# A change to a kernel

A Trainium2 kernel in Tile for eight cores. Each change is traced through the code before it is run; then its result is given, and at the end why.

## The inputs

From the reference program:

~~~python
D_MODEL = 1024
BATCH = 1
SEQ = 1024
DEPTH = 1
GM_WIDTH = D_MODEL
GM_GROUPS = 8
GM_GROUP_DIM = GM_WIDTH // GM_GROUPS
GM_CHUNK = 128
SSM_D_INNER = 2 * D_MODEL
SSM_HEAD_DIM = 64
SSM_HEADS = SSM_D_INNER // SSM_HEAD_DIM
SSM_GROUPS = 8
SSM_HEADS_PER_GROUP = SSM_HEADS // SSM_GROUPS
SSM_STATE = 128
SSM_CONV = 4
SSM_CHUNK = 128
SSM_CONV_DIM = SSM_D_INNER + 2 * SSM_GROUPS * SSM_STATE
N_BRANCH = 2
SPLITS = (
    GM_WIDTH,
    2 * GM_WIDTH,
    3 * GM_WIDTH,
    3 * GM_WIDTH + SSM_D_INNER,
    3 * GM_WIDTH + SSM_D_INNER + SSM_CONV_DIM,
    3 * GM_WIDTH + SSM_D_INNER + SSM_CONV_DIM + SSM_HEADS,
    3 * GM_WIDTH + SSM_D_INNER + SSM_CONV_DIM + SSM_HEADS + D_MODEL,
)
N_IN = 3 * GM_WIDTH + SSM_D_INNER + SSM_CONV_DIM + SSM_HEADS + N_BRANCH * D_MODEL
EPS = 1e-6
kernel_name = "hybrid_gmlp_ssd_gated_merge"
_drawn_inputs = setup_float32
def setup_float32(seed: int = 0) -> dict:
    key = jax.random.key(0)
    ks = jax.random.split(key, 24)
    nrm = jax.random.normal
    L, D = DEPTH, D_MODEL
    dt0 = jnp.exp(jax.random.uniform(ks[10], (L, SSM_HEADS), minval=np.log(1e-3), maxval=np.log(1e-1)))
    return {
        "x": nrm(ks[0], (BATCH, SEQ, D), jnp.float32),
        "c": nrm(ks[1], (BATCH, D), jnp.float32),
        "ada_w": nrm(ks[2], (L, D, 3 * D), jnp.float32) * D ** -0.5,
        "ada_b": 0.01 * nrm(ks[3], (L, 3 * D), jnp.float32),
        "norm_w": 1.0 + 0.1 * nrm(ks[4], (L, D), jnp.float32),
        "w_in": nrm(ks[5], (L, D, N_IN), jnp.float32) * D ** -0.5,
        "gm_ln_w": 1.0 + 0.1 * nrm(ks[6], (L, GM_WIDTH), jnp.float32),
        "gm_ln_b": 0.01 * nrm(ks[7], (L, GM_WIDTH), jnp.float32),
        "gm_ws": nrm(ks[8], (L, GM_GROUPS, GM_CHUNK, GM_CHUNK), jnp.float32) * GM_CHUNK ** -0.5,
        "gm_bs": 1.0 + 0.1 * nrm(ks[9], (L, GM_GROUPS, GM_CHUNK), jnp.float32),
        "conv_w": nrm(ks[11], (L, SSM_CONV, SSM_CONV_DIM), jnp.float32) * SSM_CONV ** -0.5,
        "conv_b": 0.01 * nrm(ks[12], (L, SSM_CONV_DIM), jnp.float32),
        "dt_bias": dt0 + jnp.log(-jnp.expm1(-dt0)),
        "a_log": jnp.log(jax.random.uniform(ks[13], (L, SSM_HEADS), minval=1.0, maxval=16.0)),
        "d_skip": 1.0 + 0.1 * nrm(ks[14], (L, SSM_HEADS), jnp.float32),
        "ssm_norm_w": 1.0 + 0.1 * nrm(ks[15], (L, SSM_D_INNER), jnp.float32),
        "w_proj_a": nrm(ks[16], (L, GM_WIDTH, D), jnp.float32) * GM_WIDTH ** -0.5,
        "w_proj_b": nrm(ks[17], (L, SSM_D_INNER, D), jnp.float32) * SSM_D_INNER ** -0.5,
        "w_out": nrm(ks[18], (L, D, D), jnp.float32) * D ** -0.5,
        "final_norm_w": 1.0 + 0.1 * nrm(ks[19], (D,), jnp.float32),
    }
def setup_float32(seed=0):
    import zlib
    import numpy as np
    out = dict(_drawn_inputs(seed))
    spreads = {}
    factors = {'ada_b': 5.493,
     'gm_ln_w': 3.422,
     'gm_ln_b': 39.527,
     'conv_b': 24.003,
     'd_skip': 20.294,
     'gm_bs': 2.72}
    for name, (base, spread) in spreads.items():
        noise = np.random.default_rng([zlib.crc32(name.encode()), seed]).standard_normal(out[name].shape)
        drawn = base * np.exp(spread * noise) if base else spread * noise
        out[name] = __import__('jax').numpy.asarray(drawn.astype(out[name].dtype))
    for name, factor in factors.items():
        out[name] = (out[name] * factor).astype(out[name].dtype)
    return out
def setup_inputs():
    return {k: jnp.asarray(v).astype(jnp.bfloat16) for k, v in setup_float32(0).items()}
~~~

## The kernel

This version passes the check below. Parts that the changes do not touch are left out, as marked.

~~~python
import concourse.bass as bass
import concourse.tile as tile
from concourse import mybir
from concourse.libnrt import PhysicalAddress, get_dma_mask_from_physical, logical_to_physical_core_id
from concourse.masks import make_identity
A = mybir.AluOpType
F = mybir.ActivationFunctionType
bf = mybir.dt.bfloat16
f32 = mybir.dt.float32
def chip_core(arm, r):
    phys = logical_to_physical_core_id(arm.logical - arm.logical % 8 + r, arm.node_id_4)
    return PhysicalAddress.from_phys(phys, node_id=arm.node_id_4)
GRP = [list(range(8))]
R8 = ("core_a", "core_b", "hbm")
EPS = 1e-6
def input_shard_spec():
    return {
        "x": (None, R8, None),
        "gm_ln_w": (None, R8),
        "gm_ln_b": (None, R8),
        "gm_ws": (None, R8, None, None),
        "gm_bs": (None, R8, None),
        "dt_bias": (None, R8),
        "a_log": (None, R8),
        "d_skip": (None, R8),
        "ssm_norm_w": (None, R8),
    }
def kernel(tc, ins, outs):
    nc = tc.nc
    V, S, T, P = nc.vector, nc.scalar, nc.tensor, nc.gpsimd
    nc_allow = nc.allow_low_precision("bf16 operands, fp32 accumulation") if hasattr(nc, "allow_low_precision") else None
    x = ins["x"][0]
    w_in = ins["w_in"][0]
    out = outs[0][0]
    SY = nc.sync
    ET = mybir.EngineType
    ENG = {ET.PE, ET.Activation, ET.DVE, ET.Pool, ET.SP}
    def after(late, early, why):
        tc.add_manual_dep(late.ins, early.ins.name, mybir.DependencyInfo(mybir.DependencyClass.Sync, mybir.DependencyReason.DATA), reason=why)
    with tc.sbuf_pool(name="sb", bufs=1) as sb, tc.sbuf_pool(name="wk", bufs=2) as wk, tc.psum_pool(name="mmp", bufs=4) as mmp, tc.manual_schedule(engines=ENG):
        cn = sb.tile([16, 128], bf, name="cn")
        dtb = sb.tile([128, 3, 4], bf, name="dtb")
        xown = sb.tile([128, 1024], bf, name="xown")
        SY.dma_start(out=cn[0:8, :], in_=ins["c"][0].rearrange("(k p) -> k p", p=128))
        S.dma_start(out=dtb[:, 1, :], in_=ins["a_log"][:].to_broadcast([128, 4]))
        S.dma_start(out=xown[:], in_=x)
        S.dma_start(out=cn[8:16, :], in_=ins["norm_w"][0].rearrange("(k p) -> k p", p=128))
        pid = SY.partition_id()
        w_v = w_in.rearrange("(k p) c -> p k c", p=128)
        ada_v = ins["ada_w"][0].rearrange("(k p) n -> p k n", p=128)
        ada = sb.tile([128, 8, 384], bf, name="ada", tag="ada")
        adab = sb.tile([1, 384], bf, name="adab")
        SY.dma_start(out=ada[:, :, 0:256], in_=ada_v[:, :, bass.ds(pid * 256, 256)])
        SY.dma_start(out=adab[:, 0:256], in_=ins["ada_b"][:, bass.ds(pid * 256, 256)])
        w_xbc = sb.tile([128, 8, 512], bf, name="w_xbc", tag="wx")
        def wload(tile_ap, base, mul):
            return SY.dma_start(out=tile_ap, in_=w_v[:, :, bass.ds(pid * mul + base, tile_ap.shape[-1])])
        wload(w_xbc[:, :, 384:512], 8192, 128)
        wload(w_xbc[:, :, 256:384], 7168, 128)
        w_tok = sb.tile([128, 8, 388], bf, name="w_tok")
        w_cm = sb.tile([128, 4, 8, 128], bf, name="w_cm")
        warm = sb.tile([128, 512], bf, name="warm")
        V.memset(warm[:], 0.0)
        ident = sb.tile([128, 128], bf, name="ident")
        make_identity(nc, ident[:])
        id8 = sb.tile([8, 8], f32, name="id8")
        make_identity(nc, id8[:])
        mhalf = sb.tile([128, 8], f32, name="mhalf")
        P.memset(mhalf[:], -0.5)
        xbc = sb.tile([128, 4, 3 + 1024], bf, name="xbc", tag="xbc")
        P.memset(xbc[:, :, 0:3], 0.0)
        ones = sb.tile([128, 128], bf, name="ones")
        P.memset(ones[:], 1.0)
        U = sb.tile([128, 128], bf, name="U")
        P.affine_select(out=U[:], in_=ones[:], pattern=[[1, 128]], compare_op=A.is_ge, fill=0.0, base=0, channel_multiplier=-1)
        L = sb.tile([128, 128], bf, name="L")
        P.affine_select(out=L[:], in_=ones[:], pattern=[[-1, 128]], compare_op=A.is_gt, fill=0.0, base=0, channel_multiplier=1)
        hT = sb.tile([128, 4, 8, 2, 128], bf, name="hT", tag="big2")
        hown = sb.tile([128, 4, 2, 128], bf, name="hown")
        def ht(k, lo, hi):
            return hT[:, k // 2, lo:hi, k % 2, :]
        cvo = sb.tile([128, 4, 1024], bf, name="cvo")
        szt = sb.tile([128, 8, 256], bf, name="szt")
        vg = sb.tile([128, 8, 128], bf, name="vg", tag="vg")
        gu = sb.tile([128, 1024], bf, name="gu", tag="gux")
        ug = sb.tile([128, 1024], bf, name="ug")
        SA = sb.tile([128, 8, 1, 128], bf, name="SA")
        S1 = sb.tile([128, 8, 2, 128], bf, name="S1")
        S2 = sb.tile([128, 8, 2, 128], bf, name="S2")
        def mm(shape=(128, 512), dt_=f32):
            return mmp.tile(list(shape), dt_, name="mm")
        def rsq_a(src, scale, bias, n):
            tmp = wk.tile([128, 8], f32, name="rsq")
            V.tensor_scalar(tmp[:, 0:n], src, scale, bias, A.mult, A.add)
            return tmp
        def rsq_b(dst, tmp, n):
            P.tensor_tensor(dst, tmp[:, 0:n], mhalf[:, 0:n], A.pow)
        def gather(dst, src, pat):
            with tc.collective(replica_groups=GRP, shared_outs=[dst], sems=1) as cc:
                inc = cc.remote_dma_broadcast_einops(dst, src, remote_sem=cc.sems[0], repeat=pat)
                cc.wait_inc(cc.sems[0], inc, acquire=[dst])
        def a2a(dst, src):
            with tc.collective(replica_groups=GRP, shared_outs=[dst], sems=1) as cc:
                inc = cc.remote_dma_broadcast_einops(dst.rearrange("p r a t -> p r (a t)"), src.rearrange("p r a t -> p r (a t)"), remote_sem=cc.sems[0], rearrange="R P S F -> S P R F")
                cc.wait_inc(cc.sems[0], inc, acquire=[dst])
        def warmup(n):
            ps = mm()
            for _ in range(n):
                T.matmul(ps[:], lhsT=warm[:, 0:128], rhs=warm[:], start=True, stop=True)
        mrow = sb.tile([1, 256], f32, name="mrow")
        mall = sb.tile([8, 256], f32, name="mall")
        ccm = tc.collective(replica_groups=GRP, shared_outs=[mall[:], hT[:]], sems=5)
        cc = ccm.__enter__()
        aneg = sb.tile([128, 4], f32, name="aneg")
        S.activation(aneg[:], dtb[:, 1, :], F.Exp)
        warmup(6)
        cnp = mm((128, 1024), bf)
        T.transpose(cnp[:, 0:16], cn[:], ident[0:16, 0:16])
        cs = sb.tile([128, 8], bf, name="cs")
        S.activation(cs[:], cnp[:, 0:8], F.Silu)
        ss = sb.tile([128, 1], f32, name="ss")
        rst = sb.tile([128, 1], f32, name="rst")
        junk = wk.tile([128, 1024], bf, name="junkd", bufs=1)
        V.scalar_tensor_tensor(junk[:], xown[:], 1.0, xown[:], A.mult, A.mult, accum_out=ss[:])
        rsq_b(rst[:], rsq_a(ss[:], 1.0 / 1024, EPS, 1), 1)
        normw = sb.tile([128, 8], f32, name="normw")
        V.tensor_copy(normw[:], cnp[:, 8:16])
        xn = wk.tile([128, 1024], bf, name="xsn")
        V.tensor_scalar(xn[:], xown[:], rst[:], None, A.mult)
        warmup(3)
        mps = mm()
        for k in range(8):
            T.matmul(mps[0:1, 0:256], lhsT=cs[:, k:k + 1], rhs=ada[:, k, 0:256], start=(k == 0), stop=(k == 7))
        mr = V.tensor_tensor(mrow[:], mps[0:1, 0:256], adab[:, 0:256], A.add)
        inc = cc.remote_dma_broadcast_einops(mall[:], mrow[:], remote_sem=cc.sems[0], repeat="R p f -> S (R p) f")
        cc.wait_inc(cc.sems[0], inc, acquire=[mall[:]])
        pac = tc.psum_pool(name="pa", bufs=1)
        pa = pac.__enter__()
        xps = [pa.tile([128, 4, 128], bf, name=f"xps{q}") for q in range(2)]
        for k in range(8):
            T.transpose(xps[k % 2][:, k // 2, :], xn[:, k * 128:(k + 1) * 128], ident[:])
        warmup(3)
        mtp = pa.tile([128, 16], f32, name="mtp")
        for j in range(2):
            T.transpose(mtp[:, j:16:2], mall[:, j * 128:(j + 1) * 128], id8[:])
        warmup(10)
        amul = sb.tile([128, 8], f32, name="amul")
        shf = sb.tile([128, 8], f32, name="shf")
        V.scalar_tensor_tensor(amul[:], mtp[:, 8:16], 1.0, normw[:], A.add, A.mult)
        V.tensor_copy(shf[:], mtp[:, 0:8])
        incs = []
        for k in range(8):
            o, i = hown[:, k // 2, k % 2, :], xps[k % 2][:, k // 2, :]
            if k % 2:
                he = V.tensor_scalar(o, i, amul[:, k:k + 1], shf[:, k:k + 1], A.mult, A.add)
                p = k // 2
                incs.append(cc.remote_dma_broadcast_einops(hT[:, p].rearrange("p r a t -> p r (a t)"), hown[:, p].rearrange("p a t -> p (a t)"), remote_sem=cc.sems[1 + p], repeat="R p f -> S p R f"))
            else:
                S.activation(o, i, F.Identity, scale=amul[:, k:k + 1], bias=shf[:, k:k + 1])
        cwb = sb.tile([128, 4, 5], bf, name="cwb")
        cw_v = ins["conv_w"][0].rearrange("t c -> c t")
        cb_v = ins["conv_b"][:].rearrange("o c -> c o")
        def cwload(i):
            base, mul = ((0, 256), (128, 256), (2048, 128), (3072, 128))[i]
            a = SY.dma_start(out=cwb[:, i, 0:4], in_=cw_v[bass.ds(pid * mul + base, 128), :])
            SY.dma_start(out=cwb[:, i, 4:5], in_=cb_v[bass.ds(pid * mul + base, 128), :])
            return a
        ld = wload(w_xbc[:, :, 0:256], 5120, 256)
        after(ld, mr, "modulation row goes out first")
        after(cwload(3), he, "the normalized rows go out first")
        for i in (2, 0, 1):
            cwload(i)
        wload(w_tok[:, :, 384:388], 9216, 4)
        wload(w_tok[:, :, 256:384], 1024, 128)
        wload(w_cm[:, 0], 0, 128)
        for i, n in ((0, "dt_bias"), (2, "d_skip")):
            SY.dma_start(out=dtb[:, i, :], in_=ins[n][:].to_broadcast([128, 4]))
        wload(w_cm[:, 1], 2048, 128)
        gws = sb.tile([128, 128], bf, name="gws")
        SY.dma_start(out=gws[:], in_=ins["gm_ws"][0, 0])
        gbs = sb.tile([2, 128], bf, name="gbs")
        P.memset(gbs[:], 0.0)
        SY.dma_start(out=gbs[0:1, :], in_=ins["gm_bs"][0])
        onb = sb.tile([2, 128], bf, name="onb")
        P.memset(onb[:], 1.0)
        SY.dma_start(out=onb[1:2, :], in_=ins["gm_ln_b"][:])
        sel = sb.tile([128, 2], bf, name="sel")
        P.memset(sel[:], 1.0)
        P.memset(sel[:, 0:1], 0.0)
        lnwb = sb.tile([128, 128], bf, name="lnwb")
        SY.dma_start(out=lnwb[:], in_=ins["gm_ln_w"][:].to_broadcast([128, 128]))
# ... lines 192 to 194 left out
        SY.dma_start(out=ada[:, :, 256:384], in_=ada_v[:, :, bass.ds(pid * 128 + 2048, 128)])
        SY.dma_start(out=adab[:, 256:384], in_=ins["ada_b"][:, bass.ds(pid * 128 + 2048, 128)])
        snw = sb.tile([128, 2], bf, name="snw")
        SY.dma_start(out=snw[:], in_=ins["ssm_norm_w"][0].rearrange("(i p) -> p i", p=128))
        wpa = sb.tile([128, 8, 1024], bf, name="wpa")
        wpb = sb.tile([128, 16, 1024], bf, name="wpb")
        fnw = sb.tile([128, 1024], bf, name="fnw")
        def proj_cm(w_ap, h, ps):
            for k in range(8):
                T.matmul(ps[:], lhsT=w_ap(k), rhs=ht(k, h * 4, h * 4 + 4), start=(k == 0), stop=(k == 7))
        def xbc_proj(i, h):
            ps = mm()
            proj_cm(lambda k: w_xbc[:, k, i * 128:(i + 1) * 128], h, ps)
            return ps
        def xbc_evac(i, h, ps):
            S.activation(xbc[:, i, 3 + h * 512:3 + (h + 1) * 512], ps[:], F.Identity)
        caccs = {}
        def conv(i, h, eng):
# ... lines 213 to 215 left out
            if eng is P:
                acc = wk.tile([128, 512], bf, name="caccp")
                P.tensor_scalar(acc[:], tap(0), cwf[:, i, 0:1], cwf[:, i, 4:5], A.mult, A.add)
                for t in range(1, 4):
                    tm = wk.tile([128, 512], bf, name="ctmpp")
                    P.tensor_scalar(tm[:], tap(t), cwf[:, i, t:t + 1], 0.0, A.mult, A.add)
                    a2 = wk.tile([128, 512], bf, name="caccp")[:] if t < 3 else out_
# ... lines 223 to 225 left out
            c = [c0s.pop((i, h))] + [wk.tile([128, 512], bf, name=f"cv{t}", bufs=1) for t in (1, 2, 3)]
# ... lines 227 to 233 left out
        def ctap(i, h):
            c0 = wk.tile([128, 512], bf, name="cv0", bufs=3)
            S.activation(c0[:], xbc[:, i, h * 512:h * 512 + 512], F.Identity, scale=cwf[:, i, 0:1], bias=cwf[:, i, 4:5])
            c0s[(i, h)] = c0
        def csilu(i, h):
            o = cvo[:, i, h * 512:(h + 1) * 512]
            S.activation(o, o, F.Silu)
        def v_proj(p):
            ps = mm((128, 2, 132))
            for q in range(2):
                c = p * 2 + q
                for k in range(8):
                    T.matmul(ps[:, q, :], lhsT=hT[:, k // 2, c, k % 2, :], rhs=w_tok[:, k, 256:388], start=(k == 0), stop=(k == 7))
            return ps
        def v_evac(p, ps):
            S.activation(vg[:, p * 2:p * 2 + 2, :], ps[:, :, 0:128], F.Identity)
            V.tensor_tensor(dt[:, p * 2:p * 2 + 2, :], ps[:, :, 128:132], dtb[:, 0, :].unsqueeze(1).to_broadcast([128, 2, 4]), A.add)
        dt = sb.tile([128, 8, 4], f32, name="dt")
        cwf = sb.tile([128, 4, 5], f32, name="cwf")
        def xbc_k(i, ps, ks):
            for k in ks:
                T.matmul(ps[:], lhsT=w_xbc[:, k, i * 128:(i + 1) * 128], rhs=ht(k, 0, 4), start=(k == 0), stop=(k == 7))
        def arrived(p):
            cc.wait_inc(cc.sems[1 + p], incs[p], acquire=[hT[:, p]])
        first = (3, 2, 0, 1)
        xp = {}
# ... lines 260 to 306 left out
        wo = sb.tile([128, 8, 1024], bf, name="wo", tag="big1")
        wlist = [(dst, ins[src][0].rearrange("(k p) c -> p k c", p=128), i) for dst, src, n in ((wpa, "w_proj_a", 4), (wpb, "w_proj_b", 8), (wo, "w_out", 4)) for i in range(n)]
        def wbig(lo, hi):
            first = None
            for dst, v, i in wlist[lo:hi]:
                d = SY.dma_start(out=dst[:, i * 2:(i + 1) * 2, :], in_=v[:, i * 2:(i + 1) * 2, :])
                first = first or d
            return first
        wbig(0, 7)
        snf = sb.tile([128, 2], f32, name="snf")
        P.tensor_scalar(snf[:], snw[:], 0.5, 0.0, A.mult, A.add)
        dskc = sb.tile([128, 2], f32, name="dskc")
        P.tensor_copy(dskc[0:64, :], dtb[0:64, 2, 0:4:2])
        P.tensor_copy(dskc[64:128, :], dtb[64:128, 2, 1:4:2])
        dgd = sb.tile([128, 2, 128], bf, name="dgd")
        for i in range(2):
            P.tensor_scalar(dgd[:, i, :], ident[:], dskc[:, i:i + 1], 0.0, A.mult, A.add)
        adt = sb.tile([128, 8, 4], f32, name="adt")
        ahi = sb.tile([128, 8, 4], bf, name="ahi")
        alo = sb.tile([128, 8, 4], bf, name="alo")
# ... lines 327 to 335 left out
        bst = sb.tile([128, 8, 6], f32, name="bst")
        for h in range(2):
            S.activation(gu[:, h * 512:(h + 1) * 512], pu[h][:], F.Gelu_apprx_tanh)
        ecum = sb.tile([128, 3, 8, 4], f32, name="ecum")
        dte = sb.tile([128, 8, 4], bf, name="dte")
# ... lines 341 to 343 left out
        st32 = sb.tile([128, 256], f32, name="st32")
        X = {}
        def f_gz(h):
            def go():
                psz = mm()
                proj_cm(lambda k: w_cm[:, 1, k, :], h, psz)
                thg = wk.tile([128, 512], bf, name="thg", tag="caccp")
                def ea():
                    S.activation(thg[:], psz[:], F.Tanh, scale=0.5)
                def ed():
                    sl = slice(h * 512, (h + 1) * 512)
                    gz = wk.tile([128, 512], bf, name="gz", tag="ctmpp")
                    V.scalar_tensor_tensor(gz[:], thg[:], 1.0, psz[:], A.add, A.mult)
                    V.tensor_tensor(ug[:, sl], gu[:, sl], gz[:], A.mult)
                return ea, ed
            return go
        def f_sz(p):
            def go():
                psz = mm((128, 2, 256))
                for q in range(2):
                    c = p * 2 + q
                    for k in range(8):
                        T.matmul(psz[:, q, :], lhsT=hT[:, k // 2, c, k % 2, :], rhs=w_tok[:, k, 0:256], start=(k == 0), stop=(k == 7))
                thz = wk.tile([128, 2, 256], bf, name="thg", tag="caccp")
                def ea():
                    S.activation(thz[:], psz[:], F.Tanh, scale=0.5)
                def ed():
                    V.scalar_tensor_tensor(szt[:, p * 2:p * 2 + 2, :], thz[:], 1.0, psz[:], A.add, A.mult)
                return ea, ed
            return go
        def f_gate(g, h):
            def go():
                ps = mm()
                proj_cm(lambda k: w_cm[:, 2 + g, k, :], h, ps)
                def ea():
                    S.activation(S1[:, h * 4:(h + 1) * 4, g, :], ps[:].rearrange("p (c t) -> p c t", t=128), F.Tanh, scale=0.5)
                return ea, None
            return go
        def pre(k):
            tk = slice(k * 128, (k + 1) * 128)
            tp = X["tb"]
            for i in (2, 0, 1):
                T.transpose(tp[:, i * 128:(i + 1) * 128], cvo[:, i, tk], ident[:])
            cbp = X["sm"][:, 256:384]
            T.matmul(cbp, lhsT=cvo[:, 2, tk], rhs=cvo[:, 3, tk], start=True, stop=True)
            X[k] = dict(tp=tp, cbp=cbp)
        def la(k):
            La = wk.tile([128, 4, 128], bf, name="La", bufs=4)
            P.tensor_tensor(La[:], L[:].unsqueeze(1).to_broadcast([128, 4, 128]), ahi[:, k, :].unsqueeze(2).to_broadcast([128, 4, 128]), A.mult)
            return La
        def dif(k, La):
            d = pb.tile([128, 4, 128], f32, name="dif", tag="dif")
            for r in range(4):
                T.matmul(d[:, r, :], lhsT=La[:, r, :], rhs=U[:], start=True, stop=True)
            X[k]["dif"] = d
        def send_pe(i2):
            tp2 = mm((128, 256), bf)
            for i in range(2):
                T.transpose(tp2[:, i * 128:(i + 1) * 128], X[i2]["yn"][:, i * 128:(i + 1) * 128], ident[:])
            X[i2]["tp2"] = tp2
        def send_ev(i2):
            for i in range(2):
                S.activation(S2[:, i2, i, :], X[i2]["tp2"][:, i * 128:(i + 1) * 128], F.Identity, scale=snf[:, i:i + 1])
        def norm(c):
            yn = wk.tile([128, 256], bf, name="yn", bufs=3)
            S.activation(yn[:], X[c]["yz"][:], F.Identity, scale=X[c]["ry"][:])
            X[c]["yn"] = yn
        def y_pe(j, bank="yp"):
            xj = X[j]
            tj = slice(j * 128, (j + 1) * 128)
            if j < 7:
                xj["csp"] = X["sm"][:, 0:256]
                T.matmul(xj["csp"], lhsT=xj["btk"][:], rhs=xj["xdd"][:].rearrange("p r q -> p (r q)"), start=True, stop=True)
            yp = pb.tile([128, 512], f32, name="yp", tag=bank)
            for i in range(2):
                T.matmul(yp[:, i * 128:(i + 1) * 128], lhsT=cvo[:, i, tj], rhs=dgd[:, i, :], start=(i == 0), stop=False, skip_group_check=True)
            for r in range(4):
                T.matmul(yp[:, r * 64:(r + 1) * 64], lhsT=xj["M"][:, r, :], rhs=xj["xd"][:, r, :], start=False, stop=(j == 0 and r == 3), skip_group_check=True)
            if j > 0:
                T.matmul(yp[:, 256:512], lhsT=cvo[:, 3, tj], rhs=X[j - 1]["stb"][:], start=False, stop=True, skip_group_check=True)
            xj["yp"] = yp
        def y_dve(j):
            yp = X[j]["yp"]
            yz = wk.tile([128, 256], bf, name="yz", bufs=3)
            X[j]["yz"] = yz
            if j == 0:
                return (lambda: None, lambda: None, lambda: V.tensor_tensor(yz[:], yp[:, 0:256], szt[:, j, :], A.mult))
            t1 = wk.tile([128, 256], f32, name="t1", bufs=1)
            t2 = wk.tile([128, 256], bf, name="t2", bufs=1)
            return (lambda: V.tensor_tensor(r4(t1[:]), r4(yp[:, 256:512]), ecum[:, 0, j, :].unsqueeze(2).to_broadcast([128, 4, 64]), A.mult),
                    lambda: V.tensor_tensor(t2[:], t1[:], yp[:, 0:256], A.add),
                    lambda: V.tensor_tensor(yz[:], t2[:], szt[:, j, :], A.mult))
        def y_sq(j):
            junk2 = wk.tile([128, 256], bf, name="junk2", bufs=1)
            sy = wk.tile([128, 1], f32, name="sy")
            S.activation(junk2[:], X[j]["yz"][:], F.Square, scale=0.5, accum_out=sy[:])
            X[j]["sy"] = sy
        def y_rs(j):
            tq = rsq_a(X[j]["sy"][:], 1.0 / 256, EPS, 1)
            ry = wk.tile([128, 1], f32, name="ry", bufs=3)
            rsq_b(ry[:], tq, 1)
            X[j]["ry"] = ry
        def decay(j):
            if 0 < j < 7:
                P.tensor_tensor(r4(st32[:]), r4(st32[:]), ecum[:, 2, j, :].unsqueeze(2).to_broadcast([128, 4, 64]), A.mult)
        def slot(k, filler, fev, extra_pe=None, extra_dve=None):
            j = k - 1
            La = X["La", k]
            X["sm"] = pb.tile([128, 384], f32, name="sm")
            X["tb"] = pb.tile([128, 384], bf, name="tb")
# ... lines 454 to 463 left out
            E = wk.tile([128, 4, 128], bf, name="E")
            S.activation(E[:], X[k]["dif"][:], F.Exp)
            fa()
            xd = wk.tile([128, 4, 64], bf, name="xd")
            V.tensor_tensor(xd[:], r4(X[k]["tp"][:, 0:256]), dt[:, k, :].unsqueeze(2).to_broadcast([128, 4, 64]), A.mult)
            X[k]["xd"] = xd
            btk = wk.tile([128, 128], bf, name="btk")
            V.tensor_copy(btk[:], X[k]["tp"][:, 256:384])
            X[k]["btk"] = btk
            if 0 <= j < 7:
# ... lines 474 to 477 left out
                stb = wk.tile([128, 256], bf, name="stb")
                S.copy(stb[:], st32[:])
                X[j]["stb"] = stb
            xdd = wk.tile([128, 4, 64], bf, name="xdd")
# ... lines 482 to 488 left out
            cbm = wk.tile([128, 128], bf, name="cbm")
            M = wk.tile([128, 4, 128], bf, name="M")
# ... lines 491 to 509 left out
        grow = sb.tile([1, 128], bf, name="grow")
        gall = sb.tile([1, 8, 128], bf, name="gall")
        def gate_pe():
            X["gps"] = mm()
            for k in range(8):
                T.matmul(X["gps"][0:1, 0:128], lhsT=cs[:, k:k + 1], rhs=ada[:, k, 256:384], start=(k == 0), stop=(k == 7))
# ... lines 516 to 520 left out
        cum = pb.tile([128, 3, 32], f32, name="sm")
        for q, m in enumerate((U, L, ones)):
            T.matmul(cum[:, q, :], lhsT=m[:], rhs=ahi[:].rearrange("p a b -> p (a b)"), start=True, stop=False)
            T.matmul(cum[:, q, :], lhsT=m[:], rhs=alo[:].rearrange("p a b -> p (a b)"), start=False, stop=True)
        S.activation(ecum[:].rearrange("p q a b -> p q (a b)"), cum[:], F.Exp)
        for c in range(8):
            bl = V.bn_stats(bst[:, c, :], vg[:, c, :])
        after(wbig(7, 16), bl, "the statistics go out first")
        SY.dma_start(out=fnw[:], in_=ins["final_norm_w"][:].unsqueeze(0).to_broadcast([128, 1024]))
        bsa = sb.tile([128, 8, 48], f32, name="bsa")
        V.tensor_tensor(grow[:], X["gps"][0:1, 0:128], adab[:, 256:384], A.add)
        with tc.collective(replica_groups=GRP, shared_outs=[bsa[:], gall[:]], sems=2) as cc:
            inc = cc.remote_dma_broadcast_einops(bsa[:], bst[:].rearrange("p a b -> p (a b)"), remote_sem=cc.sems[0], repeat="R p f -> S p R f")
            inc2 = cc.remote_dma_broadcast_einops(gall[:], grow[:], remote_sem=cc.sems[1], repeat="R p f -> S p R f")
            cc.wait_inc(cc.sems[0], inc, acquire=[bsa[:]])
            cc.wait_inc(cc.sems[1], inc2, acquire=[gall[:]])
        V.tensor_copy(dte[:], ecum[:, 1])
        e2 = f_sz(0)()
        e1[0]()
        e1[1]()
        WT = sb.tile([128, 128], bf, name="WT")
        gbh = sb.tile([2, 128], bf, name="gbh")
        mv = sb.tile([128, 8, 2], f32, name="mv")
        rv = sb.tile([128, 8], f32, name="rv")
        nmr = sb.tile([128, 8], f32, name="nmr")
        vn = sb.tile([128, 8, 128], bf, name="vn")
        spp = {}
        def tpw():
            X["tpw"] = mm((128, 1024), bf)
            T.transpose(X["tpw"][:, 0:128], gws[:], ident[:])
        def ln_a():
            for c in range(8):
                V.bn_aggr(mv[:, c, :], bsa[:, :, c * 6:(c + 1) * 6])
            X["tv"] = rsq_a(mv[:, :, 1], 1.0, EPS, 8)
        def ln_r():
            rsq_b(rv[:], X["tv"], 8)
        def ln_w():
            V.scalar_tensor_tensor(WT[:], X["tpw"][:, 0:128], 0.5, U[:], A.mult, A.mult)
        def ln_n():
            V.scalar_tensor_tensor(nmr[:], mv[:, :, 0], -1.0, rv[:], A.mult, A.mult)
        def ln_b(cd, ca):
            for c in cd:
                V.tensor_scalar(vn[:, c, :], vg[:, c, :], mv[:, c, 0:1], rv[:, c:c + 1], A.subtract, A.mult)
            for c in ca:
                S.activation(vn[:, c, :], vg[:, c, :], F.Identity, scale=rv[:, c:c + 1], bias=nmr[:, c:c + 1])
        def wsum():
            X["ws"] = mm((2, 128))
            T.matmul(X["ws"][:], lhsT=sel[:], rhs=WT[:], start=True, stop=True)
        def ln_g():
            V.scalar_tensor_tensor(gbh[:], gbs[:], 0.5, X["ws"][:], A.mult, A.add)
        def ln_c(h):
            hs = slice(h * 4, h * 4 + 4)
            V.tensor_tensor(vn[:, hs, :], vn[:, hs, :], lnwb[:].unsqueeze(1).to_broadcast([128, 4, 128]), A.mult)
        def spatial_pe(h):
            ps = mm()
            T.matmul(ps[:], lhsT=onb[:], rhs=gbh[:].unsqueeze(1).to_broadcast([2, 4, 128]), start=True, stop=False, skip_group_check=True)
            for q in range(4):
                T.matmul(ps[:, q * 128:(q + 1) * 128], lhsT=vn[:, h * 4 + q, :], rhs=WT[:], start=False, stop=(q == 3), skip_group_check=True)
            spp[h] = ps
        def spatial_ev(h):
            V.tensor_tensor(SA[:, h * 4:(h + 1) * 4, 0, :], spp[h][:].rearrange("p (c t) -> p c t", t=128), ug[:, h * 512:(h + 1) * 512].rearrange("p (c t) -> p c t", t=128), A.mult)
        gateb = sb.tile([128, 1024], bf, name="gateb")
        RA = sb.tile([128, 8, 1, 128], bf, name="RA")
        R1 = sb.tile([128, 8, 2, 128], bf, name="R1", tag="ada")
        R2 = sb.tile([128, 8, 2, 128], bf, name="R2", tag="xbc")
        mg = sb.tile([128, 8, 128], bf, name="mg", tag="vg")
        def gate_bc(n):
            ps = mm()
            T.matmul(ps[:], lhsT=ones[0:1, :], rhs=gall[:, n * 4:(n + 1) * 4, :], start=True, stop=True)
            X["gb", n] = ps
        def gate_ev(n):
            S.activation(gateb[:, n * 512:(n + 1) * 512], X["gb", n][:], F.Identity, scale=0.5)
        def projA(half, js=range(4), pA=None):
            pA = pA or mm((128, 4, 128))
            for jj in js:
                j = half * 4 + jj
                for q in range(8):
                    T.matmul(pA[:, jj, :], lhsT=wpa[:, q, j * 128:(j + 1) * 128], rhs=RA[:, q, 0, :], start=(q == 0), stop=(q == 7))
            return pA
        mas = {}
        def projA_ev(half, pA):
            ma = wk.tile([128, 4, 128], f32, name="ma", tag="xsn")
            V.scalar_tensor_tensor(ma[:], R1[:, half * 4:half * 4 + 4, 0, :], 1.0, pA[:], A.add, A.mult)
            mas[half] = ma
        def seq(*fs):
            def go():
                for f in fs:
                    f()
            return go
        def fl(f, *a):
            return lambda: f(*a)
        ev = slot(0, f_gz(1), e2, extra_pe=tpw, extra_dve=ln_a)
        ev = slot(1, f_sz(1), ev, extra_dve=seq(ln_w, ln_r))
        ev = slot(2, f_gate(0, 0), ev, extra_pe=wsum, extra_dve=seq(ln_n, fl(ln_b, (0,), (1,))))
        ev = slot(3, f_sz(2), ev, extra_dve=seq(ln_g, fl(ln_b, (2, 3, 4), (5,)), fl(ln_c, 0)))
        ev = slot(4, f_gate(0, 1), ev, extra_pe=fl(spatial_pe, 0), extra_dve=seq(fl(ln_b, (6,), (7,)), fl(ln_c, 1), fl(spatial_ev, 0)))
        ev = slot(5, f_sz(3), ev, extra_pe=fl(spatial_pe, 1), extra_dve=fl(spatial_ev, 1))
        ev = slot(6, f_gate(1, 0), ev, extra_pe=fl(gate_bc, 0), extra_dve=seq(fl(a2a, RA[:], SA[:]), fl(gate_ev, 0)))
        X["sm"] = pb.tile([128, 384], f32, name="sm")
        X["tb"] = pb.tile([128, 384], bf, name="tb")
        pre(7)
        dif(7, X["La", 7])
        y_pe(6)
        gate_bc(1)
        send_pe(4)
        E = wk.tile([128, 4, 128], bf, name="E")
        S.activation(E[:], X[7]["dif"][:], F.Exp)
        xd = wk.tile([128, 4, 64], bf, name="xd")
        V.tensor_tensor(xd[:], r4(X[7]["tp"][:, 0:256]), dt[:, 7, :].unsqueeze(2).to_broadcast([128, 4, 64]), A.mult)
        X[7]["xd"] = xd
        V.tensor_tensor(st32[:], st32[:], X[6]["csp"], A.add)
        stb = wk.tile([128, 256], bf, name="stb")
        S.copy(stb[:], st32[:])
        X[6]["stb"] = stb
        cbm = wk.tile([128, 128], bf, name="cbm")
        V.tensor_tensor(cbm[:], X[7]["cbp"], U[:], A.mult)
        M = wk.tile([128, 4, 128], bf, name="M")
        X[7]["M"] = M
        V.tensor_tensor(M[:], E[:], cbm[:].unsqueeze(1).to_broadcast([128, 4, 128]), A.mult)
        for f in y_dve(6):
            f()
        norm(5)
        y_pe(7, "dif")
        evl = f_gate(1, 1)()
        send_pe(5)
        pA = {}
        pA[0] = projA(0, (0, 1))
        send_ev(4)
        ev[0]()
        y_sq(6)
        y_rs(6)
        for f in y_dve(7):
            f()
        gate_ev(1)
        y_sq(7)
        y_rs(7)
        send_ev(5)
        norm(6)
        send_pe(6)
        norm(7)
        send_pe(7)
        send_ev(6)
        for i in range(2):
            V.tensor_scalar(S2[:, 7, i, :], X[7]["tp2"][:, i * 128:(i + 1) * 128], snf[:, i:i + 1], None, A.mult)
        a2a(R2[:], S2[:])
        evl[0]()
        rt = sb.tile([128, 1], f32, name="rt")
        S.activation(rt[:], mhalf[:, 0:1], F.Sqrt, scale=-1.0)
        projA(0, (2, 3), pA[0])
        pA[1] = projA(1)
        for k in range(8):
            V.tensor_tensor(wo[:, k, :], wo[:, k, :], gateb[:], A.mult)
        a2a(R1[:], S1[:])
        projA_ev(0, pA[0])
        projA_ev(1, pA[1])
        pb_.__exit__(None, None, None)
        poc = tc.psum_pool(name="po", bufs=1)
        po = poc.__enter__()
        xf = sb.tile([128, 1024], bf, name="xf", tag="gux")
        so = sb.tile([128, 5], f32, name="so")
        for qt in range(4):
            pB = mm((128, 2, 128))
            for jj in range(2):
                j = qt * 2 + jj
                for q in range(16):
                    T.matmul(pB[:, jj, :], lhsT=wpb[:, q, j * 128:(j + 1) * 128], rhs=R2[:, q // 2, q % 2, :], start=(q == 0), stop=(q == 15))
            mb = wk.tile([128, 2, 128], f32, name="mb", tag="cv0", bufs=3)
            V.scalar_tensor_tensor(mb[:], R1[:, qt * 2:qt * 2 + 2, 1, :], 1.0, pB[:], A.add, A.mult)
            V.tensor_tensor(mg[:, qt * 2:qt * 2 + 2, :], mas[qt // 2][:, qt % 2 * 2:qt % 2 * 2 + 2, :], mb[:], A.add)
        fall = sb.tile([128, 8, 1024], bf, name="fall", tag="big2")
        ccm = tc.collective(replica_groups=GRP, shared_outs=[fall[:]], sems=6)
        cc = ccm.__enter__()
        cuts = (0, 256, 512, 768, 896, 1024)
        pos = [po.tile([128, 256], f32, name=f"pos{n}") for n in range(4)] + [mm((128, 128))]
        def wout(n, ks):
            for k in ks:
                T.matmul(pos[n][:, 0:cuts[n + 1] - cuts[n]], lhsT=mg[:, k, :], rhs=wo[:, k, cuts[n]:cuts[n + 1]], start=False, stop=(k == 7), skip_group_check=True)
        def wres(n):
            T.matmul(pos[n][:, 0:cuts[n + 1] - cuts[n]], lhsT=ident[:], rhs=xown[:, cuts[n]:cuts[n + 1]], start=True, stop=False, skip_group_check=True)
        s3 = sb.tile([128, 1], f32, name="s3")
        def wsq(n):
            w = cuts[n + 1] - cuts[n]
            junk3 = wk.tile([128, 256], bf, name="junk3", tag="junk2", bufs=1)
            S.activation(junk3[:, 0:w], pos[n][:, 0:w], F.Square, accum_out=so[:, n:n + 1])
        def wxf(n):
            V.tensor_tensor(xf[:, cuts[n]:cuts[n + 1]], pos[n][:, 0:cuts[n + 1] - cuts[n]], fnw[:, cuts[n]:cuts[n + 1]], A.mult)
# ... lines 707 to 717 left out
        V.tensor_reduce(out=s3[:], in_=so[:, 0:4], axis=mybir.AxisListType.X, op=A.add)
        V.tensor_scalar(s3[:], s3[:], 1024 * EPS, 1.0 / 1024, A.add, A.mult)
        S.activation(rt[:], so[:, 4:5], F.Sqrt, scale=1.0 / 1024, bias=s3[:])
        wxf(4)
        ro = sb.tile([128, 1], f32, name="ro")
        V.reciprocal(ro[:], rt[:])
        fin = [sb.tile([128, 512], bf, name=f"fin{h}") for h in range(2)]
        for h in range(2):
            V.tensor_scalar(fin[h][:], xf[:, h * 512:(h + 1) * 512], ro[:], None, A.mult)
        parts = ((1,), (2, 3), (4, 5, 6, 7))
        for arm in tc.SwitchCoreId([ET.Pool, ET.SP]):
            rank = arm.logical % 8
            root = chip_core(arm, 0)
            if rank:
                g = [rank in p for p in parts].index(True)
                for h in range(2):
                    cc.remote_dma(fall[:, rank, h * 512:(h + 1) * 512], fin[h][:], remote_sem=cc.sems[h * 3 + g], pid=root.pnc, routing_id=root.rid, dma_engine_mask=get_dma_mask_from_physical(arm.pa.phys, root.phys))
            else:
                for h in range(2):
                    SY.dma_start(out=out[0:128, h * 512:(h + 1) * 512], in_=fin[h][:])
                cc.wait_entry_barrier(synchronizes=[fall[:]])
                for h in range(2):
                    for g, p in enumerate(parts):
                        n = sum(get_dma_mask_from_physical(chip_core(arm, r).phys, root.phys).bit_count() for r in p)
                        blk = fall[:, p[0]:p[-1] + 1, h * 512:(h + 1) * 512]
                        cc.wait_inc(cc.sems[h * 3 + g], n, acquire=[blk])
                        SY.dma_start(out=out[p[0] * 128:(p[-1] + 1) * 128, h * 512:(h + 1) * 512].rearrange("(r p) f -> p r f", p=128), in_=blk)
        ccm.__exit__(None, None, None)
        poc.__exit__(None, None, None)
~~~

## The check

Each version is built for the chip and then run in the instruction-level simulator with its race detector on. The run must end, and the outputs must be finite and agree with the reference within bounds. A version can fail by a data race, a semaphore race, a deadlock, NaN or inf, wrong values, a read of memory that it has not written, or a refusal by the build. The simulator fills memory that was never written with NaN and refuses most reads of bytes that still belong to an earlier tile. Tile gives a tile its slot at its first write; tiles of one tag take their slots in the order in which the code first writes them, while other ready work may be reordered; a deadlock over slots is found when the kernel is built.

## Change 1, to the kernel above

~~~diff
--- before.py
+++ after.py
@@ -38,14 +38,15 @@
     def after(late, early, why):
         tc.add_manual_dep(late.ins, early.ins.name, mybir.DependencyInfo(mybir.DependencyClass.Sync, mybir.DependencyReason.DATA), reason=why)
     with tc.sbuf_pool(name="sb", bufs=1) as sb, tc.sbuf_pool(name="wk", bufs=2) as wk, tc.psum_pool(name="mmp", bufs=4) as mmp, tc.manual_schedule(engines=ENG):
-        cn = sb.tile([16, 128], bf, name="cn")
+        cn = sb.tile([8, 128], bf, name="cn")
+        nw = sb.tile([8, 128], bf, name="nw")
         dtb = sb.tile([128, 3, 4], bf, name="dtb")
         xown = sb.tile([128, 1024], bf, name="xown")
-        SY.dma_start(out=cn[0:8, :], in_=ins["c"][0].rearrange("(k p) -> k p", p=128))
+        pid = SY.partition_id()
+        S.dma_start(out=xown[:], in_=x)
+        S.dma_start(out=cn[:], in_=ins["c"][0].rearrange("(k p) -> k p", p=128))
+        S.dma_start(out=nw[:], in_=ins["norm_w"][0].rearrange("(k p) -> k p", p=128))
         S.dma_start(out=dtb[:, 1, :], in_=ins["a_log"][:].to_broadcast([128, 4]))
-        S.dma_start(out=xown[:], in_=x)
-        S.dma_start(out=cn[8:16, :], in_=ins["norm_w"][0].rearrange("(k p) -> k p", p=128))
-        pid = SY.partition_id()
         w_v = w_in.rearrange("(k p) c -> p k c", p=128)
         ada_v = ins["ada_w"][0].rearrange("(k p) n -> p k n", p=128)
         ada = sb.tile([128, 8, 384], bf, name="ada", tag="ada")
@@ -111,20 +112,18 @@
         mall = sb.tile([8, 256], f32, name="mall")
         ccm = tc.collective(replica_groups=GRP, shared_outs=[mall[:], hT[:]], sems=5)
         cc = ccm.__enter__()
+        warmup(6)
+        cnp = mm((128, 1024), bf)
+        T.transpose(cnp[:, 0:8], cn[:], ident[0:8, 0:8])
+        cs = sb.tile([128, 8], bf, name="cs")
+        S.activation(cs[:], cnp[:, 0:8], F.Silu)
         aneg = sb.tile([128, 4], f32, name="aneg")
         S.activation(aneg[:], dtb[:, 1, :], F.Exp)
-        warmup(6)
-        cnp = mm((128, 1024), bf)
-        T.transpose(cnp[:, 0:16], cn[:], ident[0:16, 0:16])
-        cs = sb.tile([128, 8], bf, name="cs")
-        S.activation(cs[:], cnp[:, 0:8], F.Silu)
         ss = sb.tile([128, 1], f32, name="ss")
         rst = sb.tile([128, 1], f32, name="rst")
         junk = wk.tile([128, 1024], bf, name="junkd", bufs=1)
         V.scalar_tensor_tensor(junk[:], xown[:], 1.0, xown[:], A.mult, A.mult, accum_out=ss[:])
         rsq_b(rst[:], rsq_a(ss[:], 1.0 / 1024, EPS, 1), 1)
-        normw = sb.tile([128, 8], f32, name="normw")
-        V.tensor_copy(normw[:], cnp[:, 8:16])
         xn = wk.tile([128, 1024], bf, name="xsn")
         V.tensor_scalar(xn[:], xown[:], rst[:], None, A.mult)
         warmup(3)
@@ -136,6 +135,10 @@
         cc.wait_inc(cc.sems[0], inc, acquire=[mall[:]])
         pac = tc.psum_pool(name="pa", bufs=1)
         pa = pac.__enter__()
+        nwp = pa.tile([128, 1024], bf, name="nwp")
+        T.transpose(nwp[:, 0:8], nw[:], ident[0:8, 0:8])
+        normw = sb.tile([128, 8], f32, name="normw")
+        V.tensor_copy(normw[:], nwp[:, 0:8])
         xps = [pa.tile([128, 4, 128], bf, name=f"xps{q}") for q in range(2)]
         for k in range(8):
             T.transpose(xps[k % 2][:, k // 2, :], xn[:, k * 128:(k + 1) * 128], ident[:])
@@ -157,6 +160,8 @@
                 incs.append(cc.remote_dma_broadcast_einops(hT[:, p].rearrange("p r a t -> p r (a t)"), hown[:, p].rearrange("p a t -> p (a t)"), remote_sem=cc.sems[1 + p], repeat="R p f -> S p R f"))
             else:
                 S.activation(o, i, F.Identity, scale=amul[:, k:k + 1], bias=shf[:, k:k + 1])
+        pre_silu = sb.tile([128, 1], f32, name="pre_silu")
+        S.activation(pre_silu[:], mhalf[:, 0:1], F.Silu)
         cwb = sb.tile([128, 4, 5], bf, name="cwb")
         cw_v = ins["conv_w"][0].rearrange("t c -> c t")
         cb_v = ins["conv_b"][:].rearrange("o c -> c o")
@@ -165,11 +170,13 @@
             a = SY.dma_start(out=cwb[:, i, 0:4], in_=cw_v[bass.ds(pid * mul + base, 128), :])
             SY.dma_start(out=cwb[:, i, 4:5], in_=cb_v[bass.ds(pid * mul + base, 128), :])
             return a
-        ld = wload(w_xbc[:, :, 0:256], 5120, 256)
-        after(ld, mr, "modulation row goes out first")
+        xs_v = w_v[:, :, bass.ds(pid * 256 + 5120, 256)]
+        after(SY.dma_start(out=w_xbc[:, 0:4, 0:256], in_=xs_v[:, 0:4]), mr, "modulation row goes out first")
         after(cwload(3), he, "the normalized rows go out first")
-        for i in (2, 0, 1):
-            cwload(i)
+        cwload(2)
+        SY.dma_start(out=w_xbc[:, 4:8, 0:256], in_=xs_v[:, 4:8])
+        cwload(0)
+        cwload(1)
         wload(w_tok[:, :, 384:388], 9216, 4)
         wload(w_tok[:, :, 256:384], 1024, 128)
         wload(w_cm[:, 0], 0, 128)
@@ -529,11 +536,14 @@
         SY.dma_start(out=fnw[:], in_=ins["final_norm_w"][:].unsqueeze(0).to_broadcast([128, 1024]))
         bsa = sb.tile([128, 8, 48], f32, name="bsa")
         V.tensor_tensor(grow[:], X["gps"][0:1, 0:128], adab[:, 256:384], A.add)
+        V.tensor_scalar(grow[:], grow[:], 0.5, None, A.mult)
         with tc.collective(replica_groups=GRP, shared_outs=[bsa[:], gall[:]], sems=2) as cc:
             inc = cc.remote_dma_broadcast_einops(bsa[:], bst[:].rearrange("p a b -> p (a b)"), remote_sem=cc.sems[0], repeat="R p f -> S p R f")
             inc2 = cc.remote_dma_broadcast_einops(gall[:], grow[:], remote_sem=cc.sems[1], repeat="R p f -> S p R f")
             cc.wait_inc(cc.sems[0], inc, acquire=[bsa[:]])
             cc.wait_inc(cc.sems[1], inc2, acquire=[gall[:]])
+        gateb = sb.tile([128, 1024], bf, name="gateb")
+        SY.dma_start(out=gateb[:], in_=gall[0:1].rearrange("o r f -> o (r f)").to_broadcast([128, 1024]))
         V.tensor_copy(dte[:], ecum[:, 1])
         e2 = f_sz(0)()
         e1[0]()
@@ -579,17 +589,10 @@
             spp[h] = ps
         def spatial_ev(h):
             V.tensor_tensor(SA[:, h * 4:(h + 1) * 4, 0, :], spp[h][:].rearrange("p (c t) -> p c t", t=128), ug[:, h * 512:(h + 1) * 512].rearrange("p (c t) -> p c t", t=128), A.mult)
-        gateb = sb.tile([128, 1024], bf, name="gateb")
         RA = sb.tile([128, 8, 1, 128], bf, name="RA")
         R1 = sb.tile([128, 8, 2, 128], bf, name="R1", tag="ada")
         R2 = sb.tile([128, 8, 2, 128], bf, name="R2", tag="xbc")
         mg = sb.tile([128, 8, 128], bf, name="mg", tag="vg")
-        def gate_bc(n):
-            ps = mm()
-            T.matmul(ps[:], lhsT=ones[0:1, :], rhs=gall[:, n * 4:(n + 1) * 4, :], start=True, stop=True)
-            X["gb", n] = ps
-        def gate_ev(n):
-            S.activation(gateb[:, n * 512:(n + 1) * 512], X["gb", n][:], F.Identity, scale=0.5)
         def projA(half, js=range(4), pA=None):
             pA = pA or mm((128, 4, 128))
             for jj in js:
@@ -615,13 +618,13 @@
         ev = slot(3, f_sz(2), ev, extra_dve=seq(ln_g, fl(ln_b, (2, 3, 4), (5,)), fl(ln_c, 0)))
         ev = slot(4, f_gate(0, 1), ev, extra_pe=fl(spatial_pe, 0), extra_dve=seq(fl(ln_b, (6,), (7,)), fl(ln_c, 1), fl(spatial_ev, 0)))
         ev = slot(5, f_sz(3), ev, extra_pe=fl(spatial_pe, 1), extra_dve=fl(spatial_ev, 1))
-        ev = slot(6, f_gate(1, 0), ev, extra_pe=fl(gate_bc, 0), extra_dve=seq(fl(a2a, RA[:], SA[:]), fl(gate_ev, 0)))
+        szed = ev[1]
+        ev = slot(6, f_gate(1, 0), (ev[0], None), extra_dve=fl(a2a, RA[:], SA[:]))
         X["sm"] = pb.tile([128, 384], f32, name="sm")
         X["tb"] = pb.tile([128, 384], bf, name="tb")
         pre(7)
         dif(7, X["La", 7])
         y_pe(6)
-        gate_bc(1)
         send_pe(4)
         E = wk.tile([128, 4, 128], bf, name="E")
         S.activation(E[:], X[7]["dif"][:], F.Exp)
@@ -637,36 +640,51 @@
         M = wk.tile([128, 4, 128], bf, name="M")
         X[7]["M"] = M
         V.tensor_tensor(M[:], E[:], cbm[:].unsqueeze(1).to_broadcast([128, 4, 128]), A.mult)
-        for f in y_dve(6):
-            f()
+        y6 = y_dve(6)
+        y6[0]()
+        y6[1]()
         norm(5)
         y_pe(7, "dif")
         evl = f_gate(1, 1)()
         send_pe(5)
         pA = {}
-        pA[0] = projA(0, (0, 1))
+        pA[0] = projA(0, (0, 1, 2))
+        szed()
+        y7 = y_dve(7)
+        y7[0]()
+        y7[1]()
+        y6[2]()
+        y7[2]()
+        cc2 = tc.collective(replica_groups=GRP, shared_outs=[R2[:]], sems=1)
+        cx2 = cc2.__enter__()
+        sy2 = sb.tile([128, 2], f32, name="sy2")
+        ry2 = sb.tile([128, 2], f32, name="ry2")
         send_ev(4)
         ev[0]()
-        y_sq(6)
-        y_rs(6)
-        for f in y_dve(7):
-            f()
-        gate_ev(1)
-        y_sq(7)
-        y_rs(7)
+        for j in (6, 7):
+            junk2 = wk.tile([128, 256], bf, name="junk2", bufs=1)
+            S.activation(junk2[:], X[j]["yz"][:], F.Square, scale=0.5, accum_out=sy2[:, j - 6:j - 5])
+        rsq_b(ry2[:], rsq_a(sy2[:], 1.0 / 256, EPS, 2), 2)
         send_ev(5)
-        norm(6)
+        for j, eng in ((6, S), (7, V)):
+            yn = wk.tile([128, 256], bf, name="yn", bufs=3)
+            if j == 6:
+                S.activation(yn[:], X[j]["yz"][:], F.Identity, scale=ry2[:, 0:1])
+            else:
+                V.tensor_scalar(yn[:], X[j]["yz"][:], ry2[:, 1:2], None, A.mult)
+            X[j]["yn"] = yn
+        send_pe(7)
         send_pe(6)
-        norm(7)
-        send_pe(7)
         send_ev(6)
         for i in range(2):
             V.tensor_scalar(S2[:, 7, i, :], X[7]["tp2"][:, i * 128:(i + 1) * 128], snf[:, i:i + 1], None, A.mult)
-        a2a(R2[:], S2[:])
+        inc = cx2.remote_dma_broadcast_einops(R2[:].rearrange("p r a t -> p r (a t)"), S2[:].rearrange("p r a t -> p r (a t)"), remote_sem=cx2.sems[0], rearrange="R P S F -> S P R F")
+        cx2.wait_inc(cx2.sems[0], inc, acquire=[R2[:]])
+        cc2.__exit__(None, None, None)
         evl[0]()
         rt = sb.tile([128, 1], f32, name="rt")
         S.activation(rt[:], mhalf[:, 0:1], F.Sqrt, scale=-1.0)
-        projA(0, (2, 3), pA[0])
+        projA(0, (3,), pA[0])
         pA[1] = projA(1)
         for k in range(8):
             V.tensor_tensor(wo[:, k, :], wo[:, k, :], gateb[:], A.mult)
@@ -688,7 +706,7 @@
             V.scalar_tensor_tensor(mb[:], R1[:, qt * 2:qt * 2 + 2, 1, :], 1.0, pB[:], A.add, A.mult)
             V.tensor_tensor(mg[:, qt * 2:qt * 2 + 2, :], mas[qt // 2][:, qt % 2 * 2:qt % 2 * 2 + 2, :], mb[:], A.add)
         fall = sb.tile([128, 8, 1024], bf, name="fall", tag="big2")
-        ccm = tc.collective(replica_groups=GRP, shared_outs=[fall[:]], sems=6)
+        ccm = tc.collective(replica_groups=GRP, shared_outs=[fall[:]], sems=8)
         cc = ccm.__enter__()
         cuts = (0, 256, 512, 768, 896, 1024)
         pos = [po.tile([128, 256], f32, name=f"pos{n}") for n in range(4)] + [mm((128, 128))]
@@ -724,23 +742,23 @@
         fin = [sb.tile([128, 512], bf, name=f"fin{h}") for h in range(2)]
         for h in range(2):
             V.tensor_scalar(fin[h][:], xf[:, h * 512:(h + 1) * 512], ro[:], None, A.mult)
-        parts = ((1,), (2, 3), (4, 5, 6, 7))
-        for arm in tc.SwitchCoreId([ET.Pool, ET.SP]):
+        parts = ((1,), (2, 3), (4, 5), (6, 7))
+        for arm in tc.SwitchCoreId([ET.Pool, ET.SP, ET.Activation]):
             rank = arm.logical % 8
             root = chip_core(arm, 0)
             if rank:
                 g = [rank in p for p in parts].index(True)
                 for h in range(2):
-                    cc.remote_dma(fall[:, rank, h * 512:(h + 1) * 512], fin[h][:], remote_sem=cc.sems[h * 3 + g], pid=root.pnc, routing_id=root.rid, dma_engine_mask=get_dma_mask_from_physical(arm.pa.phys, root.phys))
+                    cc.remote_dma(fall[:, rank, h * 512:(h + 1) * 512], fin[h][:], remote_sem=cc.sems[h * 4 + g], pid=root.pnc, routing_id=root.rid, dma_engine_mask=get_dma_mask_from_physical(arm.pa.phys, root.phys))
             else:
-                for h in range(2):
-                    SY.dma_start(out=out[0:128, h * 512:(h + 1) * 512], in_=fin[h][:])
+                for h, eng in ((0, SY), (1, S)):
+                    eng.dma_start(out=out[0:128, h * 512:(h + 1) * 512], in_=fin[h][:])
                 cc.wait_entry_barrier(synchronizes=[fall[:]])
-                for h in range(2):
+                for h, eng in ((0, SY), (1, S)):
                     for g, p in enumerate(parts):
                         n = sum(get_dma_mask_from_physical(chip_core(arm, r).phys, root.phys).bit_count() for r in p)
                         blk = fall[:, p[0]:p[-1] + 1, h * 512:(h + 1) * 512]
-                        cc.wait_inc(cc.sems[h * 3 + g], n, acquire=[blk])
-                        SY.dma_start(out=out[p[0] * 128:(p[-1] + 1) * 128, h * 512:(h + 1) * 512].rearrange("(r p) f -> p r f", p=128), in_=blk)
+                        cc.wait_inc(cc.sems[h * 4 + g], n, acquire=[blk])
+                        eng.dma_start(out=out[p[0] * 128:(p[-1] + 1) * 128, h * 512:(h + 1) * 512].rearrange("(r p) f -> p r f", p=128), in_=blk)
         ccm.__exit__(None, None, None)
         poc.__exit__(None, None, None)
~~~

### Trace

1. The hunks, in order.
 - Setup: `cn` shrinks to [8,128], a new `nw` takes `norm_w`, and the load of `c` moves to the Scalar queue.
 - Prologue: `cnp` holds 8 columns, and the Silu now comes before the Exp.
 - `pa` pool: new `nwp` bank, with `normw` taken from it.
 - New `pre_silu`, reading `mhalf`.
 - `w_xbc[:, :, 0:256]` is loaded in two halves.
 - `grow` is halved; `gateb` comes from a DMA of `gall` instead of `gate_bc`/`gate_ev`.
 - `szed` is held out of slot 6, and `gate_bc` is removed there.
 - Tail: y stages for 6 and 7 are interleaved (`t1`, `t2`, `yz`), `projA` split 3+1, early collective on `R2`, new `sy2`/`ry2`, `send_pe(7)` before `send_pe(6)`.
 - End: 8 semaphores, four parts, output also issued from Scalar.

2. Prologue. `T.transpose(cnp[:, 0:8], cn[:], ident[0:8, 0:8])` takes 8 partitions to a [128,8] bf16 result. The count is even and the start is aligned, so every pair of 2-byte elements fills one PSUM word. Both tiles are fully loaded by their own DMA before use. `pid` is still taken before `ada` is sliced with it.

3. Do the PSUM banks still fit? `mmp` has 4 banks. `pa` now has `nwp` (1024 bf16 = 2048 bytes, one bank), `xps0`, `xps1` and `mtp`, which makes 4. The total is 8, exactly the banks available. `normw` is written from `nwp[:, 0:8]` before `amul` reads it. Vector reaches that copy after `mr`, and the transpose it needs follows the `mps` matmuls on TensorE, so no cycle appears.

4. `pre_silu` reads `mhalf[:, 0:1]`, which `P.memset(mhalf[:], -0.5)` filled. Silu of -0.5 is finite and the result is unused.

5. Weight halves. `xs_v[:, 0:4]` goes to k 0..3 and `xs_v[:, 4:8]` to k 4..7; together they cover all eight. Column base 5120 and width 256 match the removed `wload(w_xbc[:, :, 0:256], 5120, 256)`. The first half keeps the dependency on `mr`.

6. Gate. `V.tensor_scalar(grow[:], grow[:], 0.5, None, A.mult)` halves a bf16 value, exact in the normal range. The old path copied the gate through a ones matmul and scaled by 0.5, so the values agree. `gateb` reads the one row of `gall`, [1,8,128], as [1,1024] repeated over 128 partitions after the wait on `cc.sems[1]`. Both ends are bf16, so HWDGE need not cast, and a DMA source may repeat. The Trainium skill does not say whether a zero partition step in SBUF has a special limit; this remains a small risk. `gateb` is next read by the `wo` multiply, a tracked dependency.

7. Is `szed` safe outside slot 6? It is the second function of `f_sz(3)` and writes `szt[:, 6:8, :]`. The first readers are `y6[2]` and `y7[2]`, both after `szed()`. Passing `(ev[0], None)` gives `slot` the same form that `f_gate` returns. Does holding `psz` starve `mmp`? At `f_gate(1, 1)` the held tiles can be `psz`, gate(1,0), `tp2` of 4 and this new one: four. `szed` on Vector and `send_ev(4)` on Scalar need nothing TensorE issues after it, so slots come free for `tp2` of 5 and `pA[0]`. Part of `slot` is left out, so its own `mm` order is not counted here.

8. Transpose order. `send_pe(7)` then `send_pe(6)`: live tiles are gate(1,1), `pA[0]`, `tp2` of 7, and `tp2` of 5 until `send_ev(5)`. That Scalar evacuation precedes `send_ev(6)`, so a slot from the free pool serves `tp2` of 6. `evl[0]()`, later on Scalar, is not needed first.

9. The y stages. For j > 0, `y_dve` makes `t1 = wk.tile([128, 256], f32, name="t1", bufs=1)` and `t2 = wk.tile([128, 256], bf, name="t2", bufs=1)`. Each has one slot. The Vector order in the new tail is:
 - `y6[0]` writes t1(6).
 - `y6[1]` reads t1(6), writes t2(6).
 - `szed()`.
 - `y7[0]` writes t1(7): t1(6) has had its last read, so the slot is free.
 - `y7[1]` writes t2(7): the only t2 slot is held by t2(6).
 - `y6[2]` reads t2(6) into yz(6).
 - `y7[2]` reads t2(7).

10. Can t2(6) be released before `y7[1]`? Its last reader is `V.tensor_tensor(yz[:], t2[:], szt[:, j, :], A.mult)` in `y6[2]`, issued later on the same engine. The old code ran `for f in y_dve(6): f()` to the end before `y_dve(7)`, so one slot sufficed. Now `y7[1]` waits for a release that needs `y6[2]`, and `y6[2]` stands behind `y7[1]`.

11. Could the scheduler run `y6[2]` first? The body is under `tc.manual_schedule(engines=ENG)`, and `ENG` includes `ET.DVE`, which points to Vector keeping the written order. The skill calls Vector's queue strict FIFO, so no reorder happens on chip. Were the builder free to move ready work, `y6[2]` would be ready once `szt` is written, and the cycle would open. That is the one escape.

12. Remaining tail. `yz` has 3 slots, for 5, 6 and 7. `sy2` columns 0 and 1 come from `j - 6` for 6 and 7, both written before `rsq_a(sy2[:], 1.0 / 256, EPS, 2)`; `tmp[:, 0:2]` and `mhalf[:, 0:2]` match. The `yn` for 7 can reuse the slot of 4 after `send_pe(4)`. `projA(0, (0, 1, 2))` and `(3,)` cover jj 0..3. The `R2` exchange uses the same einops as `a2a`; its slot comes from `xbc`.

13. Final gather. Ranks 1..7 fall into (1), (2,3), (4,5), (6,7), so g is 0..3 and `h * 4 + g` is 0..7, within `sems=8`. Each semaphore is awaited once with the sum for its own senders. Scalar is now listed in `SwitchCoreId`, as its DMAs require.

14. Weighing. The values, shapes, banks and semaphore counts hold up. The zero-step SBUF source is a lesser doubt. The fault met first is the single `t2` slot: `y7[1]` needs what only the later `y6[2]` gives back. With Vector in written order this is certain on every schedule and should be found as a slot deadlock at build.

Verdict before the run: it deadlocks (chance of passing: 27 in 100).

### Result

The version deadlocked.

~~~text
concourse.bass_interp.DeadlockException: Deadlock detected!
Tile t2_1296 (needed by I-1298, InstTensorTensor from kernel.py::441) is waiting for a slot of tag 't2' (without tag= or offset=, a tile's tag is its name) of pool 'wk' (bufs=1); all of that tag's slots are held by t2_1243.
If the tiles on a line above must be live at the same time, raise bufs= for their tag or give some of them another tag.
Core 0, ins I-1299, InstTensorTensor from kernel.py::442 deadlocked waiting for instruction I-1298, InstTensorTensor from kernel.py::441 to start in instruction I-1299
Core 0, ins I-1300, InstTensorTensor from kernel.py::442 deadlocked waiting for instruction I-1298, InstTensorTensor from kernel.py::441 to complete in instruction I-1300
Core 0, ins I-1300, InstTensorTensor from kernel.py::442 deadlocked waiting for instruction I-1299, InstTensorTensor from kernel.py::442 to start in instruction I-1300
Core 0, ins I-1309, InstActivation from kernel.py::666 deadlocked waiting for instruction I-1299, InstTensorTensor from kernel.py::442 to complete in instruction I-1309
Core 0, ins I-1311, InstActivation from kernel.py::666 deadlocked waiting for instruction I-1300, InstTensorTensor from kernel.py::442 to complete in instruction I-1311
Core 0, ins I-1311, InstActivation from kernel.py::666 deadlocked waiting for instruction I-1309, InstActivation from kernel.py::666 to start in instruction I-1311
Core 0, ins I-1313, InstTensorScalarPtr from kernel.py::95 deadlocked waiting for instruction I-1309, InstActivation from kernel.py::666 to complete in instruction I-1313
Core 0, ins I-1313, InstTensorScalarPtr from kernel.py::95 deadlocked waiting for instruction I-1311, InstActivation from kernel.py::666 to complete in instruction I-1313
Core 0, ins I-1313, InstTensorScalarPtr from kernel.py::95 deadlocked waiting for instruction I-1300, InstTensorTensor from kernel.py::442 to start in instruction I-1313
Core 0, ins I-1314, InstTensorTensor from kernels/ti
~~~

## Trying a fix

Step 10 found it. The held `t2_1243` is t2(6); `t2_1296`, needed by I-1298 (line 441), is t2(7) in `y7[1]`. I-1299 (line 442) is `y6[2]`, queued behind it. Swapping these two calls frees the only slot in time and needs no memory.

~~~diff
--- before.py
+++ after.py
@@ -653,6 +653,6 @@
         y7 = y_dve(7)
         y7[0]()
+        y6[2]()
         y7[1]()
-        y6[2]()
         y7[2]()
         cc2 = tc.collective(replica_groups=GRP, shared_outs=[R2[:]], sems=1)
~~~

After the swap t2(6) has its last read in `y6[2]` before `y7[1]` writes t2(7), and `szed()` still precedes both reads of `szt`. No slot count, byte total or value changes. The risk lies in what the deadlock hid: the broadcast of `gall` out of SBUF, the early collective on `R2`, and the final gather with eight semaphores and Scalar arms. Each reads as sound, so a pass is more likely than not. Chance of passing: 77 in 100.

The patched version was refused by the build.

~~~text
AssertionError: AP partition dimension must have nonzero step
ant_traceback:   File "test.py", line 546, in test_kernel
_ret = kernel(tc, ins, outs)
File "kernel.py", line 546, in kernel
SY.dma_start(out=gateb[:], in_=gall[0:1].rearrange("o r f -> o (r f)").to_broadcast([128, 1024]))
I-671:  SP DMACopy wait:S[DMAHW3_88]>=96 wait:S[DMAHOSTGEN0_88]>=48 wait:S[collective_6_88]>=16 out=[sym_ap(gateb_670)] in=[sym_ap(gall_609)] queue=qSPDynamicHW mode=Copy oob_is_err=True cce_op=AluOpType.bypass single_packet=False ant_dge_precooked=False  update:S[DMAHW3_88]+=16 layer=timed_kernel
~~~

### A second try, on top of the first

The slot deadlock no longer shows; the build now refuses another line that it hid. The message names line 546 and I-671, an SP DMACopy from `gall_609` to `gateb_670`. In `gall[0:1].rearrange("o r f -> o (r f)").to_broadcast([128, 1024])`, dim 0 is the SBUF partition dimension: one row named 128 times has step 0, which the assertion forbids. The `fnw` load repeats its row from DRAM, where dim 0 is no partition. The change's `gateb` line is the fault. A repair must fill 128 partitions without a source in SBUF whose partition step is 0. One DMA copies the row to partition 0, then seven copy partitions 0 to n - 1 onto n to 2n - 1, n being 1 to 64. This keeps the gate off TensorE and takes no PSUM. No other printed DMA repeats an SBUF row across partitions.

~~~diff
--- before.py
+++ after.py
@@ -544,5 +544,7 @@
             cc.wait_inc(cc.sems[1], inc2, acquire=[gall[:]])
         gateb = sb.tile([128, 1024], bf, name="gateb")
-        SY.dma_start(out=gateb[:], in_=gall[0:1].rearrange("o r f -> o (r f)").to_broadcast([128, 1024]))
+        SY.dma_start(out=gateb[0:1, :], in_=gall[0:1].rearrange("o r f -> o (r f)"))
+        for e in range(7):
+            SY.dma_start(out=gateb[1 << e:2 << e, :], in_=gateb[0:1 << e, :])
         V.tensor_copy(dte[:], ecum[:, 1])
         e2 = f_sz(0)()
~~~

Every source now steps whole rows, and the copies cover 1 + 1 + 2 + 4 + 8 + 16 + 32 + 64 = 128 partitions. Each reads only rows written earlier, and Tile makes it wait for them. The `wo` multiply waits for all. Eight DMAs replace one on SP, whose next printed work is the final output, so no cycle appears. Left are refusals or races elsewhere in the change, chiefly the final gather with Scalar arms; a pass is likelier. Chance of passing: 76 in 100.

The patched version passed the check.

The run confirms both mends together: the check passes, though the patched version was not run on a chip. The patch cures both faults. The swap gives up only the place of `y6[2]` behind `y7[1]`. The doubling gives up the single broadcast DMA for eight, of which each after the first waits for rows copied before it. The bet in the forecast of the first fix that the broadcast of `gall` was sound proved wrong.

## Why change 1 failed

A slot comes free only after its tile's last use, here its last reader; that is Tile's own rule, which the message does not print. Before the change, `for f in y_dve(6): f()` ran to its end ahead of the loop over `y_dve(7)`, and this protected the one slot of `t2`. `t1` survives the interleaving with one slot because `y6[1]`, its last reader, precedes `y7[0]`.

The second fault has its own rule, printed by the second build: the partition dimension of an access pattern must have a nonzero step. A DMA source may name bytes more than once, but in SBUF dim 0 carries the partition, so one row cannot be repeated there with step 0. Before the change the gate was spread over the partitions by a matmul with `ones[0:1, :]`, which has no such source.

On a chip. The build stops while the instructions are being ordered, so no program exists and nothing reaches a chip.

The trace in hindsight. The forecast was right about the deadlock. Steps 9 and 10 decided it. Step 11 left open whether the scheduler might run `y6[2]` first; the message closes this, since `y6[2]` waits for `y7[1]` to start. Step 6 was right to doubt the zero-step SBUF source but called the risk small, and step 14 a lesser doubt: the build refused that line as soon as the deadlock was gone, so this was a second fault, certain to stop the change. The patched version no longer has that source and fills `gateb` by copies of whole rows. Step 7 rested in part on left-out lines of `slot`, and said so.

To carry over. When stages of several iterations are interleaved on one engine kept in written order, check for every tag that the last reader of the tile whose slot is to be reused does not stand behind the later tile's first write. With `bufs=1` that is the tile just before. And do not repeat an SBUF row across partitions with a partition step of 0 in an access pattern, as in this DMA source: one fault found first does not make a second, doubted line sound.
